# Two transformer layers mixing attention and retention, with dense and routed feed-forward

A Trainium2 kernel in Tile, and a series of changes to it. Each change is traced through the code, then its result is given.

Weight chunks arrive by `nc.sync.dma_start`, are split into a high part and a residual (`WH`, `WL`), and `mm3` sums three matmul products in PSUM. In `mixer`, attention and then retention run as generators that `pump` advances one step between projection matmuls. Projections evacuate through the low banks given by `bank(n)`, while `retention` uses `self.ps[3:5]` for scores, `self.ps[5:7]` for outputs and `self.ps[7]` for the first transposed keys and later the variances. The retention loop forms decayed scores per head, and gates and squares per head pair; the variances become reciprocal roots by `OP.pow`, and a 0/1 selector matmul spreads them over the channels. Semaphores derived from the recorded reads and writes of each buffer order the engines.

## The inputs

The reference program's inputs, by name, type and shape:

~~~text
x: float32 [1, 512, 1024]
ln_emb_g: float32 [1024]
ln_emb_b: float32 [1024]
w_in: float32 [2, 1024, 4864]
b_gate: float32 [2, 2048]
sink_logits: float32 [2, 8]
decay_fwd: float32 [2, 8]
decay_bwd: float32 [2, 8]
w_o_attn: float32 [2, 512, 1024]
w_o_ret: float32 [2, 512, 1024]
w_out: float32 [2, 1024, 1024]
ln1_g: float32 [2, 1024]
ln1_b: float32 [2, 1024]
ffn_w1: float32 [1, 1024, 2816]
ffn_w3: float32 [1, 1024, 2816]
ffn_w2: float32 [1, 2816, 1024]
router_w: float32 [1, 1024, 8]
router_b: float32 [1, 8]
moe_w1: float32 [1, 8, 1024, 1408]
moe_w3: float32 [1, 8, 1024, 1408]
moe_w2: float32 [1, 8, 1408, 1024]
ln2_g: float32 [2, 1024]
ln2_b: float32 [2, 1024]
~~~

## The kernel

This version passes the check below. Parts that the changes do not touch are left out, as marked.

~~~python
import numpy as np
import concourse.bass as bass
import concourse.tile as tile
from concourse import mybir
F32 = mybir.dt.float32
F32R = mybir.dt.float32r
BF = mybir.dt.bfloat16
I32 = mybir.dt.int32
AF = mybir.ActivationFunctionType
OP = mybir.AluOpType
AX = mybir.AxisListType
S, D, DEPTH, T = 512, 1024, 2, 4
KT = D // 128
NE = 8
FE = 1408
NF = FE // 128
IN_ORDER = (0, 1, 2, 5, 6, 7, 8, 9, 10, 3, 4) + tuple(range(11, 19))
FSUB = ((0, 4), (4, 8), (8, 11))
MIX_CHUNKS = 27
FF_CHUNKS = NF + 6
ALPHA = (2 * DEPTH) ** 0.25
EPS = 1e-5
KSCALE = 32 ** -0.5
RAWS = 2
BIG = 1.0e30
POOL_COLS = 1024
ARMS = (0, 128, 256, 384, 448, 512)
def _kpm(w):
    k = w.shape[0] // 128
    return w.reshape(k, 128, w.shape[1]).transpose(1, 0, 2).reshape(128, -1)
def _head_perm():
    idx = []
    for i in range(4):
        idx += list(range(64 * i, 64 * i + 64)) + list(range(64 * (i + 4), 64 * (i + 4) + 64))
    return np.array(idx)
def _ff_chunks(w1, w3, w2):
    out = []
    for f in range(NF):
        c = slice(128 * f, 128 * f + 128)
        a = np.stack([w1[:, c], w3[:, c]], 1).reshape(D, 256)
        out.append(_kpm(a))
# ... lines 42 to 55 left out
def chunk_widths():
    mix = [2048] * MIX_CHUNKS
    ff = [2048] * NF + [512 * (b - a) for _ in range(2) for a, b in FSUB]
    return mix + ff * 2 + mix + ff * NE
def pack(inp):
# ... lines 61 to 63 left out
    for h in range(2):
        c = slice(FE * h, FE * h + FE)
        parts += _ff_chunks(g['ffn_w1'][0][:, c], g['ffn_w3'][0][:, c], g['ffn_w2'][0][c])
    parts += _mix_chunks(g['w_in'][1], g['w_o_attn'][1], g['w_o_ret'][1], g['w_out'][1])
# ... lines 68 to 76 left out
                          np.stack([g['decay_fwd'], g['decay_bwd']], 1).ravel(),
                          g['router_b'].ravel()])[None, :]
    return {'x': np.ascontiguousarray(g['x'][0]), 'wts': wts, 'lnv': lnv, 'bg': bg, 'rw': rw,
            'row': np.ascontiguousarray(row), 'cst': constants()}
CST = {}
def constants():
    p = np.arange(128)[:, None].astype(np.float64)
    cols, off = [], 0
    def add(name, a):
        nonlocal off
        a = np.asarray(a, np.float32)
        CST[name] = (off, a.shape[1])
        cols.append(a)
        off += a.shape[1]
    add('ident', np.eye(128))
    z = np.zeros((128, 30))
    z[:64, 14] = 1 / 64
    z[64:, 15] = 1 / 64
    add('zone', z)
    sel = np.zeros((128, 16))
    for r in range(16):
        sel[r, r] = 1
        sel[32 + r, r] = 1
    add('sel', sel)
    qs = np.zeros((128, 4))
    for i in range(4):
        qs[:64, i] = 2.0 ** (i + 1)
        qs[64:, i] = 2.0 ** (i + 5)
    add('qs', qs)
    add('misc', np.concatenate([np.full((128, 1), -0.5), np.full((128, 1), EPS), p, 127 - p], 1))
    add('sel4', p // 32 == np.arange(4)[None, :])
    add('iota8', np.tile(np.arange(8.0), (128, 4)))
    add('tri', (p < np.arange(128)[None, :]))
    add('tokid', np.concatenate([np.concatenate([p, p * 0 + 128.0 * t, p * 0 + 1], 1) for t in range(4)], 1))
    add('dump', 512 + p + 128 * np.arange(4)[None, :])
    q = np.arange(128)[:, None]
    kj = np.arange(384)[None, :]
    dist = np.abs(q - kj + 128)
    add('dist', np.where(dist <= 128, -8.0 * dist, -BIG))
    mm = np.arange(128)[None, :]
    add('dF', np.maximum(mm - p, 0))
    add('dB', np.maximum(p - mm, 0))
    add('mF', mm >= p)
    add('mB', p > mm)
# ... lines 121 to 123 left out
    add('iota', np.tile(np.arange(512.0) + 1, (128, 1)))
    return np.ascontiguousarray(np.concatenate(cols, 1))
constants()
CW = sum(n for _, n in CST.values())
PERSIST = ('ident', 'zone', 'sel', 'qs', 'misc', 'sel4', 'iota8', 'tri', 'tokid', 'dump')
PW = sum(CST[n][1] for n in PERSIST)
class Kern:
# ... lines 131 to 140 left out
    def alloc(self, p, ps, dr):
        t = lambda n, s, d=F32: p.tile([128] + s, d, name=n)
# ... lines 143 to 151 left out
        self.mv = self.sm[:, 304:312].rearrange("p (t c) -> p t c", t=4)
        self.ve, self.rs = self.sm[:, 312:316], self.sm[:, 316:320]
        self.ps = [ps.tile([128, 512], F32, name=f'ps{i}') for i in range(8)]
        self.xd = dr.tile([S, D], F32, name='xd')
        self.pk = [dr.tile([256, S], F32, name=f'pk{j}') for j in range(4)]
        self.acc = [dr.tile([2 * S, 512], F32, name=f'acc{h}') for h in range(2)]
        a, r = self.A, self.RA
        self.VR = a[:, 0:2048].rearrange("p (t c) -> p t c", t=4)
        self.G = a[:, 2048:6144].rearrange("p (d i s) -> p d i s", d=2, i=4)
        self.GR = a[:, 0:4096].rearrange("p (m s) -> p m s", m=8)
        self.GA = a[:, 6144:10240].rearrange("p (m s) -> p m s", m=8)
        self.X = a[:, 6144:10240].rearrange("p (t c) -> p t c", t=4)
        self.TMP = a[:, 10240:17920]
        self.QP = r[:, 0:4096].rearrange("p (h s) -> p h s", h=8)
        self.KP = r[:, 4096:8192].rearrange("p (h s) -> p h s", h=8)
        self.ATH = r[:, 8192:10240].rearrange("p (i s) -> p i s", i=4)
        self.ATL = r[:, 10240:12288].rearrange("p (i s) -> p i s", i=4)
        self.QT = [r[:, 12288:12800], r[:, 12800:13312]]
        self.HH = r[:, 0:NF * 512].rearrange("p (f s) -> p f s", f=NF)
        self.HL = r[:, NF * 512:2 * NF * 512].rearrange("p (f s) -> p f s", f=NF)
# ... lines 172 to 186 left out
        self.RWP = r[:, 12288:13312].rearrange("p (k m) -> p k m", k=KT)
    def cs(self, name):
        o, n = CST[name]
        return self.cst[:, o:o + n]
    def load_const(self, dst, first, last):
        o = CST[first][0]
        n = CST[last][0] + CST[last][1] - o
        self.nc.sync.dma_start(dst[:, 0:n], self.cst_d[:, o:o + n])
    def raw_of(self, i):
        if i < self.moe0:
            return self.RAW[i % RAWS]
        return self.RAW2[(i - self.moe0) % len(self.RAW2)]
    def w_dma_to(self, n):
        while self.dma_next <= min(n, len(self.widths) - 1):
            i = self.dma_next
            w = self.widths[i]
            src = bass.AP(tensor=self.wts.tensor, offset=self.wts.offset + self.offs[i], ap=[[w, 128], [1, w]])
            if i == 0:
                for a in (0, 1024):
                    self.nc.sync.dma_start(self.raw_of(i)[:, a:a + 1024], src[:, a:a + 1024])
            else:
                self.nc.sync.dma_start(self.raw_of(i)[:, :w], src)
            self.dma_next += 1
    def w_split(self, i, pool=0):
# ... lines 211 to 215 left out
        for a in range(0, w, c):
            b = min(w, a + c)
            self.nc.scalar.copy(h[:, a:b], raw[:, a:b])
            m = max(a, min(b, w - pool))
            if m > a:
                self.nc.vector.tensor_sub(l[:, a:m], raw[:, a:m], h[:, a:m])
            if b > m:
                self.nc.gpsimd.tensor_sub(l[:, m:b], raw[:, m:b], h[:, m:b])
    def w_begin(self, i, pool=0):
        self.w_split(i + 1, pool)
        self.w_dma_to(i + 1 + self.depth)
    def w_view(self, i, k):
        w = self.widths[i]
        return (self.WH[i % 2][:, :w].rearrange("p (k c) -> p k c", k=k),
                self.WL[i % 2][:, :w].rearrange("p (k c) -> p k c", k=k))
    def mm3(self, out, ah, al, bh, bl, first, last):
        mm = self.nc.tensor.matmul
        mm(out, ah, bh, start=first, stop=False)
        mm(out, ah, bl, start=False, stop=False)
        mm(out, al, bh, start=False, stop=last)
    def bank(self, n):
        b = self.ps[self.bank_i % n]
        self.bank_i += 1
        return b
    def pump(self):
        while self.side:
            try:
                next(self.side[0])
                return
            except StopIteration:
                self.side.pop(0)
    def drain_side(self):
        while self.side:
            self.pump()
    def split_out(self, hi, lo, src):
        self.nc.scalar.copy(hi, src)
        self.nc.vector.tensor_sub(lo, src, hi)
    def ln_load(self, i, dst=None):
        dst = self.TMP if dst is None else dst
        self.ln_g, self.ln_b = dst[:, 0:1024], dst[:, 1024:2048]
        for j, o in ((2 * i, self.ln_g), (2 * i + 1, self.ln_b)):
            src = bass.AP(tensor=self.lnv.tensor, offset=self.lnv.offset + j * D, ap=[[0, 128], [1, D]])
            self.nc.sync.dma_start(o, src)
    def ln_stats(self, t, h):
        st = self.sm[:, 16 * t + 6 * h:16 * t + 6 * h + 6]
        self.nc.vector.bn_stats(st, self.X[:, t, 512 * h:512 * h + 512])
    def ln_prep(self, t, n=1):
        nc = self.nc
        for j in range(t, t + n):
            nc.vector.bn_aggr(self.mv[:, j, :], self.sm[:, 16 * j:16 * j + 12])
        nc.gpsimd.tensor_scalar(self.ve[:, t:t + n], self.mv[:, t:t + n, 1], EPS, None, op0=OP.add)
        nc.gpsimd.tensor_tensor(self.rs[:, t:t + n], self.ve[:, t:t + n], self.cs('misc')[:, 0:1].to_broadcast([128, n]), OP.pow)
    def ln_nm(self, t):
        self.nc.vector.scalar_tensor_tensor(self.ve[:, t:t + 1], self.mv[:, t, 0:1], -1.0, self.rs[:, t:t + 1],
                                            op0=OP.mult, op1=OP.mult)
    def ln_main(self, t, how='vv', w=512, nm_done=False):
        nc = self.nc
        mu, rs, nm = self.mv[:, t, 0:1], self.rs[:, t:t + 1], self.ve[:, t:t + 1]
# ... lines 274 to 286 left out
    def x_transpose(self, t, banks):
        nc = self.nc
        ident = self.cs('ident')
        for h in range(2):
            b = banks[h]
            for k in range(4):
                nc.tensor.transpose(b[:, 128 * k:128 * k + 128], self.X[:, t, 512 * h + 128 * k:512 * h + 128 * k + 128], ident)
            self.split_out(self.XH[:, 4 * h:4 * h + 4, 128 * t:128 * t + 128],
                           self.XL[:, 4 * h:4 * h + 4, 128 * t:128 * t + 128], b.rearrange("p (k c) -> p k c", k=4))
    def x_spill(self, t):
        self.nc.sync.dma_start(self.xd[128 * t:128 * t + 128, :], self.X[:, t, :])
    def wst(self, i, m, b, tk=slice(0, S), mid=()):
        wh, wl = self.w_view(i, KT)
        c = slice(128 * m, 128 * m + 128)
        for k in range(KT):
            self.mm3(b[:, tk], wh[:, k, c], wl[:, k, c], self.XH[:, k, tk], self.XL[:, k, tk], k == 0, k == KT - 1)
            if k in mid:
                self.pump()
    def proj(self, i, nb, evac, mid=()):
        self.w_begin(i)
        for m in range(2):
            b = self.bank(nb)
            self.wst(i, m, b, mid=mid)
            evac(m, b)
            self.pump()
    def head(self, c0, ev0, ev1):
        bk = [self.ps[4 + j] for j in range(4)]
        lo, hi = slice(0, 256), slice(256, 512)
        for m in range(2):
            self.wst(c0, m, bk[m], lo)
        yield
        self.w_begin(c0)
        yield
        for m in range(2):
            self.wst(c0 + 1, m, bk[2 + m], lo)
        yield
        for n, ev in ((0, ev0), (1, ev1)):
            for m in range(2):
                self.wst(c0 + n, m, bk[2 * n + m], hi)
                if ev is ev0 or ev is ev1:
                    ev(m, bk[2 * n + m])
            if n == 0:
                self.w_begin(c0 + 1)
    def setup(self):
# ... lines 331 to 344 left out
        n = 2 * 8 + 2 * 2 * 8 + 8
        nc.sync.dma_start(self.rowt, bass.AP(tensor=self.row_d.tensor, offset=self.row_d.offset, ap=[[0, 128], [1, n]]))
        self.sink = self.rowt[:, 0:16]
        self.rb = self.rowt[:, 48:56]
# ... lines 349 to 352 left out
    def log_sigmoid(self):
# ... lines 354 to 356 left out
        ab, u, den, z, z2, acc = (w[:, j, :] for j in range(6))
        g = nc.gpsimd
        nc.scalar.activation(ab, d, AF.Abs)
        nc.scalar.activation(u, ab, AF.Exp, scale=-1.0)
# ... lines 361 to 376 left out
        g.tensor_tensor(t, self.lg.rearrange("p (a b) -> p a b", b=4),
                        self.cs('sel4')[:, None, :].to_broadcast([128, 8, 4]), OP.mult)
        g.tensor_add(t[:, :, 0:2], t[:, :, 0:2], t[:, :, 2:4])
        g.tensor_add(self.lgq[:, :, None], t[:, :, 0:1], t[:, :, 1:2])
    def emb(self, head):
        def trans(t, j):
            self.x_transpose(t, self.ps[2 * j:2 * j + 2])
            self.x_spill(t)
# ... lines 385 to 389 left out
        self.ln_nm(1)
        self.ln_main(0, 'avp', nm_done=True)
        self.ln_main(1, 'avp', nm_done=True)
        self.w_split(0, POOL_COLS)
        self.w_dma_to(RAWS)
# ... lines 395 to 402 left out
        self.ln_main(2, 'ap')
        self.ln_main(3, 'av')
        next(head)
        trans(2, 0)
# ... lines 407 to 410 left out
    def attention(self, l):
        nc = self.nc
        tm = self.TMP
        P = [[tm[:, 1024 + 400 * (2 * s + g):1424 + 400 * (2 * s + g)] for g in range(2)] for s in range(3)]
        PT = [[tm[:, 3424 + 384 * (2 * s + g):3808 + 384 * (2 * s + g)] for g in range(2)] for s in range(2)]
        dist = tm[:, 4960:5344]
        ident = self.cs('ident')
        units = [(i, n) for i in range(4) for n in range(4)]
        sb, tb, obs = self.ps[3:5], self.ps[5:7], (self.ps[2], self.ps[7])
        vt = self.ps[5]
        for t in range(4):
            nc.tensor.transpose(vt[:, 128 * t:128 * t + 128], self.vat[:, 128 * t:128 * t + 128], ident)
        nc.vector.tensor_copy(self.VA.rearrange("p t c -> p (t c)"), vt)
        def keys(n):
            return max(n - 1, 0), min(n + 1, 3)
        def cols(u, g):
            o = 256 + 4 * (2 * (u % 2) + g)
            return (self.sm[:, o + j:o + j + 1] for j in range(4))
        def scores(u):
            i, n = units[u]
            j0, j1 = keys(n)
            w = 128 * (j1 - j0 + 1)
            c0 = 128 * (j0 - n + 1)
            qs, ks = slice(128 * n, 128 * n + 128), slice(128 * j0, 128 * j0 + w)
            for g in range(2):
                h = 4 * g + i
                r = slice(64 * g, 64 * g + 64)
                nc.tensor.matmul(sb[g][:, :w], self.QP[:, h, qs], self.KP[:, g, ks], start=True, stop=False)
                nc.tensor.matmul(sb[g][:, :w], self.QP[r, h, qs], self.KP[r, 2, ks], start=False, stop=True)
            for g in range(2):
                h = 4 * g + i
                p = P[u % 3][g]
                sk = self.sink[:, 8 * l + h:8 * l + h + 1]
                mx, ng, sm, ri = cols(u, g)
                nc.gpsimd.tensor_copy(p[:, 0:1], sk)
                nc.vector.tensor_tensor_reduce(p[:, 1:1 + w], sb[g][:, :w], dist[:, c0:c0 + w],
                                               0.125 * 2.0 ** -(h + 1), sk, OP.add, OP.max, mx)
                nc.vector.tensor_scalar(ng, mx, -1.0, None, op0=OP.mult)
                nc.scalar.activation(p[:, :1 + w], p[:, :1 + w], AF.Exp, bias=ng, accum_out=sm)
        def normalise(u):
            j0, j1 = keys(units[u][1])
            w = 128 * (j1 - j0 + 1)
            for g in range(2):
                mx, ng, sm, ri = cols(u, g)
                nc.vector.reciprocal(ri, sm)
            for g in range(2):
                mx, ng, sm, ri = cols(u, g)
                p = P[u % 3][g]
                nc.vector.tensor_scalar(p[:, 1:1 + w], p[:, 1:1 + w], ri, None, op0=OP.mult)
        def trans(u):
# ... lines 461 to 463 left out
            for g in range(2):
                for j in range(j1 - j0 + 1):
                    nc.tensor.transpose(tb[g][:, 128 * j:128 * j + 128], P[u % 3][g][:, 1 + 128 * j:129 + 128 * j], ident)
            nc.scalar.copy(PT[u % 2][0][:, :w], tb[0][:, :w])
            nc.vector.tensor_copy(PT[u % 2][1][:, :w], tb[1][:, :w])
        def av(u):
            i, n = units[u]
            j0, j1 = keys(n)
            ob = obs[i % 2]
            for j in range(j0, j1 + 1):
                for g in range(2):
                    nc.tensor.matmul(ob[64 * g:64 * g + 64, 128 * n:128 * n + 128],
                                     self.VA[:, j, 64 * g:64 * g + 64],
                                     PT[u % 2][g][:, 128 * (j - j0):128 * (j - j0) + 128],
                                     start=(j == j0), stop=(j == j1))
            if n == 3:
                self.split_out(self.ATH[:, i, :], self.ATL[:, i, :], ob)
        U = len(units)
        for s in range(U + 3):
            if 1 <= s <= U:
                normalise(s - 1)
            if s >= 3:
                av(s - 3)
            if 2 <= s <= U + 1:
                trans(s - 2)
            if s < U:
                scores(s)
            yield
    def ret_tiles(self):
        tm = self.TMP
        self.r_cst = tm[:, 0:512].rearrange("p (a d s) -> p a d s", a=2, d=2)
        self.r_tab = tm[:, 512:2560].rearrange("p (h d s) -> p h d s", h=8, d=2)
        self.r_w = [tm[:, 2560 + 1024 * j:3584 + 1024 * j].rearrange("p (c d s) -> p c d s", c=4, d=2) for j in range(2)]
        self.r_k = tm[:, 2560:3584].rearrange("p (m s) -> p m s", m=2)
        self.r_qd = tm[:, 3584:4096].rearrange("p (m d s) -> p m d s", m=2, d=2)
        self.r_c2 = tm[:, 4096:4480]
        self.r_kd = tm[:, 4480:4496].rearrange("p (d h) -> p d h", d=2)
        self.r_gc = tm[:, 4496:4500].rearrange("p (d m) -> p d m", d=2)
        self.r_q = tm[:, 4608:6144].rearrange("p (m d c s) -> p m d c s", m=2, d=2, c=3)
        self.r_st = tm[:, 6144:7680].rearrange("p (d c m s) -> p d c m s", d=2, c=3, m=2)
        self.r_kt = self.A[:, 8192:9728].rearrange("p (d c f) -> p d c f", d=2, c=3)
    def ret_tables(self, l):
# ... lines 506 to 511 left out
        for d in range(2):
            c = 16 * l + 8 * d
            nc.scalar.activation(self.r_kd[:, d, :], self.lg[:, c:c + 8], AF.Exp, scale=self.cs('misc')[:, 3 - d:4 - d])
        nc.scalar.activation(self.r_gc, lgq[:, l], AF.Exp, scale=128.0)
    def ev_qdec(self, m, b):
        for d in range(2):
            x = b[:, 128 - 128 * d:512 - 128 * d].rearrange("p (c s) -> p c s", c=3)
            self.nc.vector.tensor_tensor(self.r_q[:, m, d], x, self.r_qd[:, m, d, None, :].to_broadcast([128, 3, 128]), OP.mult)
    def retention(self, l):
        nc = self.nc
        tm = self.TMP
        sbk, yb, var = self.ps[3:5], self.ps[5:7], self.ps[7]
        zone, ident = self.cs('zone'), self.cs('ident')
        bd = self.r_c2[:, 256:384]
        def scores(h):
            for j in range(4):
                c = slice(128 * j, 128 * j + 128)
                nc.tensor.matmul(sbk[h % 2][:, c], self.KP[:, h, c], self.QP[:, h, c], start=True, stop=True)
            sv = sbk[h % 2].rearrange("p (c s) -> p c s", c=4)
            nc.vector.tensor_tensor(self.r_w[h % 2], sv[:, :, None, :].to_broadcast([128, 4, 2, 128]),
                                    self.r_tab[:, h, None].to_broadcast([128, 4, 2, 128]), OP.mult)
        def av(h):
            g = h % 2
            for j in range(4):
                w = self.r_w[g][:, j].rearrange("p d s -> p (d s)")
                nc.tensor.matmul(yb[j // 2][64 * g:64 * g + 64, 256 * (j % 2):256 * (j % 2) + 256],
                                 self.VR[:, j, 64 * h:64 * h + 64], w, start=j % 2 == 0, stop=False, skip_group_check=True)
        def cross(i):
            r = slice(64 * (i % 2), 64 * (i % 2) + 64)
            for d in range(2):
                for c in range(3):
                    j = c + 1 - d
                    o = 256 * (j % 2) + 128 * d
                    nc.tensor.matmul(yb[j // 2][:, o:o + 128], self.r_st[r, d, c, i // 2, :], self.r_q[r, i // 2, d, c, :],
                                     start=False, stop=True, skip_group_check=True)
        def silu(i):
            sq = tm[:, 512 * i:512 * i + 1024].rearrange("p (d s) -> p d s", d=2)
            for d, eng in ((0, nc.gpsimd), (1, nc.vector)):
                g = self.G[:, d, i, :]
                nc.scalar.activation(sq[:, d, :], g, AF.Sigmoid)
                eng.tensor_tensor(g, g, sq[:, d, :], OP.mult)
        def squares(i):
            sq = tm[:, 512 * i:512 * i + 1024].rearrange("p (d s) -> p d s", d=2)
            for hb in range(2):
                c = slice(256 * hb, 256 * hb + 256)
                y = yb[hb].rearrange("p (c d s) -> p d c s", c=2, d=2)
                nc.scalar.activation(sq[:, :, c].rearrange("p d (c s) -> p d c s", c=2), y, AF.Square)
                g = self.G[:, :, i, c].rearrange("p d (c s) -> p d c s", c=2)
                nc.vector.tensor_tensor(g, g, y, OP.mult)
        def variances(i):
            for d in range(2):
                q = 2 * i + d
                nc.tensor.matmul(var[0:16, :], zone[:, 14 - 2 * q:30 - 2 * q], tm[:, 512 * (i + d):512 * (i + d) + 512],
                                 start=(q == 0), stop=(q == 7))
        def k_trans(m):
            b = self.ps[7 - 2 * m]
            for j in range(4):
                nc.tensor.transpose(b[:, 128 * j:128 * j + 128], self.r_k[:, m, 128 * j:128 * j + 128], ident)
            bv = b.rearrange("p (c h e) -> p c h e", c=4, h=4)
            for d in range(2):
                nc.vector.tensor_tensor(
                    self.r_kt[:, d, :, 128 * m:128 * m + 128].rearrange("p c (h e) -> p c h e", h=4), bv[:, d:d + 3],
                    self.r_kd[:, d, None, 4 * m:4 * m + 4, None].to_broadcast([128, 3, 4, 32]), OP.mult)
        def kv(d, c, b):
            j = c + d
            for i in range(4):
                nc.tensor.matmul(b[64 * (i % 2):64 * (i % 2) + 64, 128 * (i // 2):128 * (i // 2) + 128],
                                 self.r_kt[:, d, c, 64 * i:64 * i + 64], self.VR[:, j, 128 * i:128 * i + 128],
                                 start=True, stop=True)
            nc.vector.tensor_tensor(self.r_st[:, d, c], b.rearrange("p (m s) -> p m s", m=2),
                                    bd[:, None, :].to_broadcast([128, 2, 128]), OP.mult)
        def state(d, c, c0):
            for m in range(2):
                nc.vector.scalar_tensor_tensor(self.r_st[:, d, c, m, :], self.r_st[:, d, c0, m, :], self.r_gc[:, d, m:m + 1],
                                               self.r_st[:, d, c, m, :], op0=OP.mult, op1=OP.add)
        for i in range(4):
            for h in (2 * i, 2 * i + 1):
                for d in range(2):
                    c = 16 * l + 8 * d + h
                    nc.scalar.activation(self.r_tab[:, h, d, :], self.r_cst[:, 0, d, :], AF.Exp, scale=self.lg[:, c:c + 1])
            t = self.r_tab[:, 2 * i:2 * i + 2]
            nc.gpsimd.tensor_tensor(t, t, self.r_cst[:, 1, None].to_broadcast([128, 2, 2, 128]), OP.mult)
            if i % 2:
                yield
        while not self.qk_ready:
            yield
        k_trans(0)
        yield
        k_trans(1)
        yield
        yield
        for c in range(3):
            kv(0, c, sbk[c % 2][:, 0:256])
            kv(1, 2 - c, yb[c % 2][:, 0:256])
            if c:
                state(0, c, c - 1)
                state(1, 2 - c, 3 - c)
            yield
        for s in range(9):
            if s >= 3 and s % 2:
                variances((s - 3) // 2)
            if s < 8:
                scores(s)
            if s >= 1:
                av(s - 1)
                if s % 2 == 0:
                    cross(s // 2 - 1)
                    squares(s // 2 - 1)
                else:
                    silu(s // 2)
            yield
        variances(3)
        v = nc.vector
        v16, vt, rt = tm[0:16, 2560:3072], tm[:, 3072:3136], tm[:, 3136:3200]
        rs = self.QT[0]
        nc.gpsimd.memset(rs[0:64, :].bitcast(F32), 0.0)
        nc.scalar.copy(v16, var[0:16, :])
        yield
        for t in range(4):
            nc.tensor.transpose(var[:, 16 * t:16 * t + 16], v16[:, 128 * t:128 * t + 128], ident[0:16, 0:16])
        v.tensor_scalar(vt, var[:, 0:64], EPS, None, op0=OP.add)
        nc.gpsimd.tensor_tensor(rt, vt, self.cs('misc')[:, 0:1].to_broadcast([128, 64]), OP.pow)
        for _ in range(8):
            yield
        for t in range(4):
            nc.tensor.transpose(var[0:16, 128 * t:128 * t + 128], rt[:, 16 * t:16 * t + 16], ident)
        v.tensor_copy(rs[0:16, :], var[0:16, :])
        v.tensor_sub(rs[32:48, :], var[0:16, :], rs[0:16, :])
        def selector(i):
            o = self.QT[1][0:64, 256 * (i % 2):256 * (i % 2) + 256].rearrange("p (c e) -> p c e", c=4)
            nc.gpsimd.tensor_copy(o, self.cs('sel')[0:64, 4 * i:4 * i + 4, None].to_broadcast([64, 4, 64]))
        selector(0)
        yield
        yield
        bk = [self.ps[5:7], self.ps[3:5]]
        for i in range(5):
            if i < 4:
                if i < 3:
                    selector(i + 1)
                for d in range(2):
                    c = 256 * (i % 2) + 128 * d
                    nc.tensor.matmul(bk[i % 2][d], self.QT[1][0:64, c:c + 128], rs[0:64, :], start=True, stop=True)
            if i >= 1:
                for d in range(2):
                    g = self.G[:, d, i - 1, :]
                    v.tensor_mul(g, g, bk[(i - 1) % 2][d])
                t = self.G[:, 0, i - 1, :]
                nc.gpsimd.tensor_add(t, t, self.G[:, 1, i - 1, :])
                nc.scalar.copy(self.QP[:, 2 * i - 2, :], t)
                nc.gpsimd.tensor_sub(self.KP[:, 2 * i - 2, :], t, self.QP[:, 2 * i - 2, :])
            yield
    def ev_q(self, j):
        nc = self.nc
        qs = self.cs('qs')
        def f(m, b):
            i = 2 * j + m
            for g in range(2):
                a = slice(64 * g, 64 * g + 64)
                z = slice(64 - 64 * g, 128 - 64 * g)
                h = 4 * g + i
                s = qs[a, i:i + 1]
                nc.scalar.activation(self.QP[a, h, :], b[a], AF.Copy, scale=s)
                nc.vector.scalar_tensor_tensor(self.QP[z, h, :], b[a], s, self.QP[a, h, :], op0=OP.mult, op1=OP.subtract)
        return f
    def mixer_head(self, base):
        return self.head(base, self.ev_q(0), self.ev_q(1))
    def mixer(self, l, base, nxt):
        nc = self.nc
        tm = self.TMP
        self.vat = tm[:, 0:512]
        self.VA = tm[:, 512:1024].rearrange("p (t c) -> p t c", t=4)
        self.load_const(tm[:, 4960:5344], 'dist', 'dist')
        cc = base + 2
        def ev_kv(m, b):
            if m == 0:
                for g in range(2):
                    a, z = slice(64 * g, 64 * g + 64), slice(64 - 64 * g, 128 - 64 * g)
                    nc.scalar.copy(self.KP[a, g, :], b[a])
                    nc.scalar.copy(self.KP[z, g, :], b[a])
                    nc.vector.tensor_sub(self.KP[a, 2, :], b[a], self.KP[a, g, :])
            else:
                nc.scalar.copy(self.vat, b)
        self.proj(cc, 3, ev_kv)
        cc += 1
        self.side = [self.attention(l)]
        for j in range(2):
            self.w_begin(cc)
            wh, wl = self.w_view(cc, KT)
            for t in range(4):
                b = self.bank(2)[:, 0:256]
                tk = slice(128 * t, 128 * t + 128)
                for k in range(KT):
                    self.mm3(b, self.XH[:, k, tk], self.XL[:, k, tk], wh[:, k, :], wl[:, k, :], k == 0, k == KT - 1)
                bv = b.rearrange("p (h e) -> p h e", h=4)
                mu = self.sm[:, 272 + 4 * t:276 + 4 * t]
                nc.vector.tensor_reduce(mu, bv, AX.X, OP.add)
                nc.vector.scalar_tensor_tensor(
                    self.VR[:, t, 256 * j:256 * j + 256].rearrange("p (h e) -> p h e", h=4),
                    mu[:, :, None].to_broadcast([128, 4, 64]), -1.0 / 64, bv, op0=OP.mult, op1=OP.add)
                self.pump()
            cc += 1
        for d in range(2):
            for j in range(2):
                def ev_g(m, b, d=d, j=j):
                    nc.vector.tensor_copy(self.G[:, d, 2 * j + m, :], b)
# ... lines 717 to 720 left out
        self.load_const(self.r_c2, 'pos1', 'bd')
        self.load_const(tm[:, 0:512], 'dF', 'mB')
        self.ret_tables(l)
        self.qk_ready = False
        self.side = [self.retention(l)]
        def ev_qk(dst, rep, scale, pk):
            def f(m, b):
                if dst is self.QP:
                    self.ev_qdec(m, b)
                else:
                    nc.scalar.activation(self.r_k[:, m, :], b, AF.Copy, scale=scale)
                hi, lo = self.QT if m == 0 else (tm[:, 6144:6656].bitcast(F32R), tm[:, 6656:7168].bitcast(F32R))
                nc.scalar.activation(hi, b, AF.Copy, scale=scale)
                nc.vector.scalar_tensor_tensor(lo, b, scale, hi, op0=OP.mult, op1=OP.subtract)
# ... lines 735 to 739 left out
            return f
        self.proj(cc, 3, ev_qk(self.QP, (0, 0, 1, 1), 1.0, self.pk[0:2]))
        self.proj(cc + 1, 3, ev_qk(self.KP, (0, 1, 0, 1), KSCALE, self.pk[2:4]))
        cc += 2
        self.qk_ready = True
        self.pump()
        def ev_gate(dst, gi, j):
            def f(m, b):
                q = 2 * j + m
                c = 16 * l + 8 * gi + q
                nc.scalar.activation(dst[:, q, :], b, AF.Sigmoid, bias=self.bg[:, c:c + 1])
            return f
# ... lines 752 to 759 left out
        for j in range(4):
            self.w_begin(cc)
            wh, wl = self.w_view(cc, KT)
            for m in range(2):
                q = 2 * j + m
                c = slice(128 * m, 128 * m + 128)
                ba, br = self.bank(8), self.bank(8)
                for k in range(4):
                    self.mm3(ba, wh[:, k, c], wl[:, k, c], self.ATH[:, k, :], self.ATL[:, k, :], k == 0, k == 3)
                for k in range(4):
                    self.mm3(br, wh[:, 4 + k, c], wl[:, 4 + k, c], self.QP[:, 2 * k, :], self.KP[:, 2 * k, :], k == 0, k == 3)
                t1 = tm[:, 2048 + 1024 * (q % 2):2560 + 1024 * (q % 2)]
                t2 = tm[:, 2560 + 1024 * (q % 2):3072 + 1024 * (q % 2)]
                nc.vector.tensor_mul(t1, self.GA[:, q, :], ba)
                nc.vector.tensor_mul(t2, self.GR[:, q, :], br)
                nc.gpsimd.tensor_add(t1, t1, t2)
                self.split_out(self.XH[:, q, :], self.XL[:, q, :], t1)
            cc += 1
        for t in range(T):
            nc.sync.dma_start(self.X[:, t, :], self.xd[128 * t:128 * t + 128, :])
        def wo_mm(ch, t, b, kh):
            wh, wl = self.w_view(ch, 4)
            tk = slice(128 * t, 128 * t + 128)
            for k in range(4):
                kk = 4 * kh + k
                self.mm3(b, self.XH[:, kk, tk], self.XL[:, kk, tk], wh[:, k, :], wl[:, k, :],
                         kh == 0 and k == 0, kh == 1 and k == 3)
        self.tok_out([(cc, cc + 1), (cc + 2, cc + 3)], wo_mm, True, nxt, spill=l == 1, last=l == 1)
        assert cc + 4 == base + MIX_CHUNKS
    def tok_out(self, groups, mmf, first, nxt=None, spill=False, last=False):
        nc = self.nc
        def add(t, h, b):
            x = self.X[:, t, 512 * h:512 * h + 512]
            if first:
                nc.vector.scalar_tensor_tensor(x, x, ALPHA, b, op0=OP.mult, op1=OP.add)
            else:
                nc.vector.tensor_add(x, x, b)
            if nxt:
                self.ln_stats(t, h)
        def trans(t, j):
            self.x_transpose(t, self.ps[2 * j:2 * j + 2])
            if spill:
                self.x_spill(t)
        for h, chunks in enumerate(groups):
            bk = self.ps[4 * h:4 * h + 4]
            split = nxt and h == 1
            lead = chunks[:-2] if split else chunks
            for n, ch in enumerate(lead):
                self.w_begin(ch)
                for t in range(T):
                    mmf(ch, t, bk[t], n)
                    if n == len(chunks) - 1:
                        add(t, h, bk[t])
            if not split:
                continue
            n, a, b = len(lead), chunks[-2], chunks[-1]
            self.w_begin(a)
            mmf(a, 0, bk[0], n)
            mmf(b, 0, bk[0], n + 1)
            add(0, 1, bk[0])
            self.ln_prep(0)
            self.ln_main(0)
            mmf(a, 1, bk[1], n)
            mmf(b, 1, bk[1], n + 1)
            trans(0, 0)
            add(1, 1, bk[1])
            self.ln_prep(1)
            self.ln_main(1)
            mmf(a, 2, bk[2], n)
            mmf(a, 3, bk[3], n)
            trans(1, 1)
            self.w_begin(b)
            if last:
                self.w_dma_to(self.moe0 + 4)
            mmf(b, 2, bk[2], n + 1)
            add(2, 1, bk[2])
            self.ln_prep(2)
# ... lines 837 to 853 left out
        def ev(m, b):
            if m == 0:
                g = st['g'] = self.FT[f % len(self.FT)][:, :n]
                nc.scalar.activation(g, b[:, :n], AF.Silu)
            else:
                g = st['g']
                nc.vector.tensor_mul(g, g, b[:, :n])
                self.split_out(self.HH[:, f, :n], self.HL[:, f, :n], g)
        return ev
    def zero_dump(self):
        z = self.TMP[:, 4928:5440]
        self.nc.gpsimd.memset(z, 0.0)
        for h in range(2):
            dv = self.acc[h][S:2 * S, :].rearrange("(r p) c -> p r c", p=128)
            self.nc.gpsimd.dma_start(dv, z[:, None, :].to_broadcast([128, 4, 512]))
    def ff_head(self, base):
        self.FT = [self.TMP[:, 2048 + 512 * j:2560 + 512 * j] for j in range(4)]
        return self.head(base, self.ev_ff(0), self.ev_ff(1))
# ... lines 872 to 880 left out
            def mmf(ch, t, b, n):
                a, z = FSUB[n]
                wh, wl = self.w_view(ch, z - a)
                tk = slice(128 * t, 128 * t + 128)
                for f in range(a, z):
                    self.mm3(b, self.HH[:, f, tk], self.HL[:, f, tk], wh[:, f - a, :], wl[:, f - a, :],
                             f == 0, f == NF - 1)
# ... lines 888 to 916 left out
    def routing(self):
# ... lines 918 to 936 left out
        AB = self.AB
# ... lines 938 to 972 left out
    def one_hots(self, e, eng):
        for t in range(4):
            eng.tensor_scalar(self.OHS[:, t, :], self.iota, self.rkm[:, t, e:e + 1], None, op0=OP.is_equal)
    def list_mm(self, e, b, c0, c1):
        for c in range(4):
            for t in range(4):
                self.nc.tensor.matmul(b[:, 6 * c + c0:6 * c + c1], self.OHS[:, t, 128 * c:128 * c + 128],
                                      self.TID[:, e, t, c0:c1], start=t == 0, stop=t == 3)
# ... lines 981 to 994 left out
    def list_gate(self, e, b):
        bv = b[:, 0:24].rearrange("p (c w) -> p c w", c=4)
        o = 4 * (e % 2)
        self.nc.vector.tensor_reduce(self.GS[:, o:o + 4], bv[:, :, 3:6], AX.X, OP.add)
    def gather(self, e, c):
        o = 4 * (e % 2) + c
        self.nc.gpsimd.indirect_dma_start(
            out=self.XG[:, c, :], out_offset=None, in_=self.xd[:, :],
            in_offset=bass.IndirectOffsetOnAxis(ap=self.LST[:, o:o + 1], axis=0))
    def gathers(self, e):
        nc, tc = self.nc, self.tc
        pool = mybir.EngineType.Pool
        val = nc.values_load(self.CAT[0:1, e:e + 1], engines=(pool,), min_val=0, max_val=len(ARMS) - 1)
        for k in tc.Switch({pool: val}, len(ARMS)):
            for c in range(1, -(-ARMS[k] // 128)):
                self.gather(e, c)
# ... lines 1011 to 1033 left out
    def next_list(self, e, b):
        if e + 1 < NE:
            self.list_mm(e + 1, b, 0, 6)
            self.list_tok(e + 1, b)
            self.list_gate(e + 1, b)
            self.gather(e + 1, 0)
            self.gathers(e + 1)
# ... lines 1041 to 1121 left out
    def g_transpose(self, a, z):
        nc = self.nc
        j = a // 4
        b = self.ps[3 + j % 2]
        for i in range(z - a):
            nc.tensor.transpose(b[:, 128 * i:128 * i + 128], self.GT[j % 2][:, 128 * i:128 * i + 128], self.cs('ident'))
        bv = b[:, :128 * (z - a)].rearrange("p (i s) -> p i s", i=z - a)
        self.split_out(self.HH[:, a:z, 0:128], self.HL[:, a:z, 0:128], bv)
# ... lines 1130 to 1141 left out
    def acc_init(self, t0, eng):
        nc = self.nc
        for t in (t0, t0 + 1):
            x = self.X[:, t, :]
            eng.mul(x, x, ALPHA)
            for h in range(2):
                nc.sync.dma_start(self.acc[h][128 * t:128 * t + 128, :], x[:, 512 * h:512 * h + 512])
# ... lines 1149 to 1160 left out
    def final_load(self, h):
        for t in range(T):
            self.nc.sync.dma_start(self.XG[:, t, 512 * h:512 * h + 512], self.acc[h][128 * t:128 * t + 128, :])
    def final_stats(self, h):
        for t in range(T):
            self.ln_stats(t, h)
# ... lines 1167 to 1170 left out
        def right(t):
            x = self.X[:, t, z]
            nc.scalar.activation(x, x, AF.Identity, bias=nm[:, t:t + 1], scale=rs[:, t:t + 1])
            g.tensor_mul(x, x, self.ln_g[:, z])
            g.tensor_add(x, x, self.ln_b[:, z])
            if t == T - 1:
                nc.scalar.dma_start(self.out[128 * t:128 * t + 128, z], x)
        def left(t):
            x, mu, r = self.X[:, t, a], mv[:, t, 0:1], rs[:, t:t + 1]
            v.scalar_tensor_tensor(x, x, mu, self.ln_g[:, a], op0=OP.subtract, op1=OP.mult)
            v.scalar_tensor_tensor(x, x, r, self.ln_b[:, a], op0=OP.mult, op1=OP.add)
            if t == T - 1:
                nc.sync.dma_start(self.out[128 * t:128 * t + 128, a], x)
            else:
                nc.sync.dma_start(self.out[128 * t:128 * t + 128, :], self.X[:, t, :])
# ... lines 1186 to 1202 left out
    def place_slots(self, nch):
        for c in range(nch):
            self.nc.gpsimd.tensor_scalar(self.XH[:, c, :], self.iota, self.sm[:, 296 + c:297 + c], None, op0=OP.is_equal)
# ... lines 1206 to 1220 left out
        def add(t):
            x = self.X[:, t, 512:1024]
            nc.vector.tensor_add(x, x, bt[t])
# ... lines 1224 to 1233 left out
    def router_wrap(self):
        r = self.router_head()
        yield from r
def build(tc, args):
    with tc.tile_pool(name='sb', bufs=1) as p, \
            tc.tile_pool(name='ps', bufs=1, space=bass.MemoryType.PSUM) as ps, \
            tc.tile_pool(name='dr', bufs=1, space=bass.MemoryType.DRAM) as dr, \
            tc.manual_schedule():
        k = Kern(tc, args)
        k.alloc(p, ps, dr)
        k.body()
_NAMES = ('x', 'wts', 'lnv', 'bg', 'rw', 'row', 'cst')
def kernel(**inputs):
# ... lines 1247 to 1251 left out
    for name in _NAMES:
        a = packed[name]
        arrays[f"in_{name}_dram"] = a
        args.append(nc.dram_tensor(f"in_{name}_dram", a.shape, mybir.dt.from_np(a.dtype), kind="ExternalInput").ap())
    out = nc.dram_tensor("out_0_dram", (S, D), F32, kind="ExternalOutput").ap()
# ... lines 1257 to 1261 left out
~~~

## The check

Each version is built for the chip and then run in the instruction-level simulator with its race detector on. The run must end, and the outputs must be finite and agree with the reference within bounds. A version can fail by a data race (a PSUM bank conflict among them), a semaphore race, a deadlock, NaN or inf, wrong values, a read of memory that it has not written, or a refusal by the build. The simulator fills memory that was never written with NaN and refuses most reads of bytes that still belong to an earlier tile. Tile gives a tile its slot at its first write; tiles of one tag take their slots in the order in which the code first writes them, while other ready work may be reordered; a deadlock over slots is found when the kernel is built.

## Change 1, to the kernel above

~~~diff
--- before.py
+++ after.py
@@ -607,29 +607,34 @@
                 state(0, c, c - 1)
                 state(1, 2 - c, 3 - c)
             yield
-        for s in range(9):
-            if s >= 3 and s % 2:
-                variances((s - 3) // 2)
-            if s < 8:
-                scores(s)
-            if s >= 1:
-                av(s - 1)
-                if s % 2 == 0:
-                    cross(s // 2 - 1)
-                    squares(s // 2 - 1)
-                else:
-                    silu(s // 2)
+        for i in range(4):
+            scores(2 * i)
+            scores(2 * i + 1)
+            if i:
+                variances(i - 1)
+            silu(i)
             yield
+            av(i)
+            cross(i)
+            squares(i)
+            yield
+        yield
         variances(3)
         v = nc.vector
-        v16, vt, rt = tm[0:16, 2560:3072], tm[:, 3072:3136], tm[:, 3136:3200]
+        v16, vt, rt = tm[:, 2560:3072], tm[:, 3072:3136], tm[:, 3136:3200]
         rs = self.QT[0]
-        nc.gpsimd.memset(rs[0:64, :].bitcast(F32), 0.0)
-        nc.scalar.copy(v16, var[0:16, :])
+        vb = (var, sbk[0])
+        nc.gpsimd.memset(rs.bitcast(F32), 0.0)
+        for d in range(2):
+            r = slice(32 * d, 32 * d + 8)
+            nc.scalar.copy(v16[r, :], var[r, :])
         yield
-        for t in range(4):
-            nc.tensor.transpose(var[:, 16 * t:16 * t + 16], v16[:, 128 * t:128 * t + 128], ident[0:16, 0:16])
-        v.tensor_scalar(vt, var[:, 0:64], EPS, None, op0=OP.add)
+        for d in range(2):
+            r = slice(32 * d, 32 * d + 8)
+            for t in range(4):
+                nc.tensor.transpose(vb[d][:, 8 * t:8 * t + 8], v16[r, 128 * t:128 * t + 128], ident[r, r])
+            v.tensor_scalar(vt.rearrange("p (t c) -> p t c", t=4)[:, :, 8 * d:8 * d + 8],
+                            vb[d][:, 0:32].rearrange("p (t c) -> p t c", t=4), EPS, None, op0=OP.add)
         nc.gpsimd.tensor_tensor(rt, vt, self.cs('misc')[:, 0:1].to_broadcast([128, 64]), OP.pow)
         for _ in range(8):
             yield
~~~

The change regroups the `retention` loop into four passes of two heads, calling `av(i)` once per pass, and copies and transposes the variances from rows 0:8 and 32:40 of `var`. Two things are to be checked: whether the four `av(i)` calls accumulate all eight heads into `yb`, and whether `variances` writes the rows of `var` that the new copies into `v16` read.

`av(h)` sets `g = h % 2` and serves one head: `self.VR[:, j, 64 * h:64 * h + 64]` with `self.r_w[g]`, into partitions 64g to 64g+64 of `yb`. The new loop calls it with i = 0 to 3, while `scores(2 * i)` and `scores(2 * i + 1)` have filled `r_w` with heads 2i and 2i+1. `av` never takes the values of heads 4 to 7, and `av(1)` pairs head 1's values with head 3's weights. These are wrong numbers, but finite ones.

`variances` still writes `var[0:16, :]`, at rows 4i+2d and 4i+2d+1. The copies take rows 0:8 and 32:40. `var` is `self.ps[7]`, where `k_trans(0)` transposed scaled keys over all 128 partitions, so rows 32:40 hold keys of both signs. They reach the upper 8 of each 16 `vt` columns; `EPS` of 1e-5 leaves keys below -1e-5 negative, and `OP.pow` with -0.5 turns them into NaN. The next transposes carry them into rows 8:16 of `var[0:16, :]`, which `v.tensor_copy(rs[0:16, :], var[0:16, :])` reads before any output can be compared.

Verdict: it produces NaN or inf.

Result: the version produced NaN or inf.

~~~text
NonfiniteError: ps7_84 has 2037 nan elements, 24.86572265625%
~~~

## Change 2, to the kernel above

~~~diff
--- before.py
+++ after.py
@@ -95,8 +95,9 @@
     add('zone', z)
     sel = np.zeros((128, 16))
     for r in range(16):
-        sel[r, r] = 1
-        sel[32 + r, r] = 1
+        i, d, half = r // 4, r // 2 % 2, r % 2
+        sel[8 * d + 2 * i + half, r] = 1
+        sel[32 + 8 * d + 2 * i + half, r] = 1
     add('sel', sel)
     qs = np.zeros((128, 4))
     for i in range(4):
@@ -434,9 +435,8 @@
             qs, ks = slice(128 * n, 128 * n + 128), slice(128 * j0, 128 * j0 + w)
             for g in range(2):
                 h = 4 * g + i
-                r = slice(64 * g, 64 * g + 64)
                 nc.tensor.matmul(sb[g][:, :w], self.QP[:, h, qs], self.KP[:, g, ks], start=True, stop=False)
-                nc.tensor.matmul(sb[g][:, :w], self.QP[r, h, qs], self.KP[r, 2, ks], start=False, stop=True)
+                nc.tensor.matmul(sb[g][:, :w], self.QP[:, h, qs], self.KP[:, 2 + g, ks], start=False, stop=True)
             for g in range(2):
                 h = 4 * g + i
                 p = P[u % 3][g]
@@ -530,12 +530,13 @@
             sv = sbk[h % 2].rearrange("p (c s) -> p c s", c=4)
             nc.vector.tensor_tensor(self.r_w[h % 2], sv[:, :, None, :].to_broadcast([128, 4, 2, 128]),
                                     self.r_tab[:, h, None].to_broadcast([128, 4, 2, 128]), OP.mult)
-        def av(h):
-            g = h % 2
+        def av(i):
             for j in range(4):
-                w = self.r_w[g][:, j].rearrange("p d s -> p (d s)")
-                nc.tensor.matmul(yb[j // 2][64 * g:64 * g + 64, 256 * (j % 2):256 * (j % 2) + 256],
-                                 self.VR[:, j, 64 * h:64 * h + 64], w, start=j % 2 == 0, stop=False, skip_group_check=True)
+                for g in range(2):
+                    h = 2 * i + g
+                    w = self.r_w[g][:, j].rearrange("p d s -> p (d s)")
+                    nc.tensor.matmul(yb[j // 2][64 * g:64 * g + 64, 256 * (j % 2):256 * (j % 2) + 256],
+                                     self.VR[:, j, 64 * h:64 * h + 64], w, start=j % 2 == 0, stop=False, skip_group_check=True)
         def cross(i):
             r = slice(64 * (i % 2), 64 * (i % 2) + 64)
             for d in range(2):
@@ -560,9 +561,8 @@
                 nc.vector.tensor_tensor(g, g, y, OP.mult)
         def variances(i):
             for d in range(2):
-                q = 2 * i + d
-                nc.tensor.matmul(var[0:16, :], zone[:, 14 - 2 * q:30 - 2 * q], tm[:, 512 * (i + d):512 * (i + d) + 512],
-                                 start=(q == 0), stop=(q == 7))
+                nc.tensor.matmul(var[32 * d:32 * d + 8, :], zone[:, 14 - 2 * i:22 - 2 * i], tm[:, 512 * (i + d):512 * (i + d) + 512],
+                                 start=(i == 0), stop=(i == 3))
         def k_trans(m):
             b = self.ps[7 - 2 * m]
             for j in range(4):
@@ -607,29 +607,34 @@
                 state(0, c, c - 1)
                 state(1, 2 - c, 3 - c)
             yield
-        for s in range(9):
-            if s >= 3 and s % 2:
-                variances((s - 3) // 2)
-            if s < 8:
-                scores(s)
-            if s >= 1:
-                av(s - 1)
-                if s % 2 == 0:
-                    cross(s // 2 - 1)
-                    squares(s // 2 - 1)
-                else:
-                    silu(s // 2)
+        for i in range(4):
+            scores(2 * i)
+            scores(2 * i + 1)
+            if i:
+                variances(i - 1)
+            silu(i)
             yield
+            av(i)
+            cross(i)
+            squares(i)
+            yield
+        yield
         variances(3)
         v = nc.vector
-        v16, vt, rt = tm[0:16, 2560:3072], tm[:, 3072:3136], tm[:, 3136:3200]
+        v16, vt, rt = tm[:, 2560:3072], tm[:, 3072:3136], tm[:, 3136:3200]
         rs = self.QT[0]
-        nc.gpsimd.memset(rs[0:64, :].bitcast(F32), 0.0)
-        nc.scalar.copy(v16, var[0:16, :])
+        vb = (var, sbk[0])
+        nc.gpsimd.memset(rs.bitcast(F32), 0.0)
+        for d in range(2):
+            r = slice(32 * d, 32 * d + 8)
+            nc.scalar.copy(v16[r, :], var[r, :])
         yield
-        for t in range(4):
-            nc.tensor.transpose(var[:, 16 * t:16 * t + 16], v16[:, 128 * t:128 * t + 128], ident[0:16, 0:16])
-        v.tensor_scalar(vt, var[:, 0:64], EPS, None, op0=OP.add)
+        for d in range(2):
+            r = slice(32 * d, 32 * d + 8)
+            for t in range(4):
+                nc.tensor.transpose(vb[d][:, 8 * t:8 * t + 8], v16[r, 128 * t:128 * t + 128], ident[r, r])
+            v.tensor_scalar(vt.rearrange("p (t c) -> p t c", t=4)[:, :, 8 * d:8 * d + 8],
+                            vb[d][:, 0:32].rearrange("p (t c) -> p t c", t=4), EPS, None, op0=OP.add)
         nc.gpsimd.tensor_tensor(rt, vt, self.cs('misc')[:, 0:1].to_broadcast([128, 64]), OP.pow)
         for _ in range(8):
             yield
@@ -638,8 +643,8 @@
         v.tensor_copy(rs[0:16, :], var[0:16, :])
         v.tensor_sub(rs[32:48, :], var[0:16, :], rs[0:16, :])
         def selector(i):
-            o = self.QT[1][0:64, 256 * (i % 2):256 * (i % 2) + 256].rearrange("p (c e) -> p c e", c=4)
-            nc.gpsimd.tensor_copy(o, self.cs('sel')[0:64, 4 * i:4 * i + 4, None].to_broadcast([64, 4, 64]))
+            o = self.QT[1][:, 256 * (i % 2):256 * (i % 2) + 256].rearrange("p (c e) -> p c e", c=4)
+            nc.gpsimd.tensor_copy(o, self.cs('sel')[:, 4 * i:4 * i + 4, None].to_broadcast([128, 4, 64]))
         selector(0)
         yield
         yield
@@ -650,7 +655,7 @@
                     selector(i + 1)
                 for d in range(2):
                     c = 256 * (i % 2) + 128 * d
-                    nc.tensor.matmul(bk[i % 2][d], self.QT[1][0:64, c:c + 128], rs[0:64, :], start=True, stop=True)
+                    nc.tensor.matmul(bk[i % 2][d], self.QT[1][:, c:c + 128], rs, start=True, stop=True)
             if i >= 1:
                 for d in range(2):
                     g = self.G[:, d, i - 1, :]
@@ -688,7 +693,8 @@
                     a, z = slice(64 * g, 64 * g + 64), slice(64 - 64 * g, 128 - 64 * g)
                     nc.scalar.copy(self.KP[a, g, :], b[a])
                     nc.scalar.copy(self.KP[z, g, :], b[a])
-                    nc.vector.tensor_sub(self.KP[a, 2, :], b[a], self.KP[a, g, :])
+                    nc.vector.tensor_sub(self.KP[a, 2 + g, :], b[a], self.KP[a, g, :])
+                    nc.vector.tensor_sub(self.KP[z, 2 + g, :], b[a], self.KP[a, g, :])
             else:
                 nc.scalar.copy(self.vat, b)
         self.proj(cc, 3, ev_kv)
~~~

The change regroups `retention` by head pairs, moves variance rows to 0:8 and 32:40, reorders `sel`, and widens the selector and attention residual matmuls to 128 partitions. Two things are to be checked: whether the row order from `variances` through `v16`, `vt` and `rs` matches `sel`, and whether `silu(i)` overwrites `tm` only after `scores(2 * i + 1)` and `variances(i - 1)` have read it.

`variances(i)` takes `zone[:, 14 - 2 * i:22 - 2 * i]`, so zone columns 14 and 15 land on rows 2i and 2i+1 of `var[32 * d:32 * d + 8, :]`. The two groups lie in quadrants 0 and 1; by the Trainium skill's PSUM page a start clears only quadrants it writes, so neither disturbs the other. The transposes move row 2i+half into `vt` column 16t+8d+2i+half, filling all 64 columns. `rs` row 8d+2i+half and its residual at 32 more then meet `sel` rows of the same numbers in column r = 4i+2d+half, which `selector(i)` reads. The orders match.

`silu(i)` writes `tm` columns 512i to 512i+1024. `r_tab` heads 2i and 2i+1 end at 512i+1024, and `variances(i - 1)` reads 512(i-1) to 512(i+1). All three readers are written before `silu(i)`, so the recorded accesses order each overwrite.

`av(i)` takes heads 2i and 2i+1 from both `r_w` buffers into separate partition halves of `yb`, so a start in one half leaves the other alone. In attention, `KP` slots 2 and 3 are written on both halves; the 128-row product adds only the residual-by-residual term.

Verdict: it passes the check.

Result: the version passed the check.

## Change 3, on top of change 2

~~~diff
--- before.py
+++ after.py
@@ -655,7 +655,7 @@
                     selector(i + 1)
                 for d in range(2):
                     c = 256 * (i % 2) + 128 * d
-                    nc.tensor.matmul(bk[i % 2][d], self.QT[1][:, c:c + 128], rs, start=True, stop=True)
+                    nc.tensor.matmul(bk[i % 2][d], self.QT[1][0:64, c:c + 128], rs[0:64, :], start=True, stop=True)
             if i >= 1:
                 for d in range(2):
                     g = self.G[:, d, i - 1, :]
~~~

The change narrows the matmul that broadcasts `rs` through the selector from 128 contraction partitions to partitions 0:64 of `self.QT[1]` and `rs`. Two things are to be checked: whether every row of `rs` and `sel` that contributes to the product lies in partitions 0:64, and whether partitions 0:64 of both operands are fully written before the matmul reads them.

In the version it starts from, `sel` is set at `sel[8 * d + 2 * i + half, r]` and at the same row plus 32. With d and half at most 1 and i at most 3, the rows are 0 to 15 and 32 to 47. `rs` is cleared whole by `nc.gpsimd.memset(rs.bitcast(F32), 0.0)`, then receives `rs[0:16, :]` and `rs[32:48, :]`. Partitions 64:128 therefore held zero in both operands, and dropping them removes only zero terms.

The memset covers all 512 columns of `rs`, and the two vector writes follow on rows inside 0:64. `selector(i)` writes all 128 partitions of 256 columns, starting at 256 * (i % 2). The matmul reads 128 columns from c = 256 * (i % 2) + 128 * d, inside that half, with d = 0 or 1. `selector(0)` stands before the loop and `selector(i + 1)` one pass ahead in the other half, so recorded accesses place every write before its matmul. Partitions 0:64 are fully written, and the sum is unchanged.

Verdict: it passes the check.

Result: the version passed the check.

## Change 4, to the kernel above

~~~diff
--- before.py
+++ after.py
@@ -560,9 +560,8 @@
                 nc.vector.tensor_tensor(g, g, y, OP.mult)
         def variances(i):
             for d in range(2):
-                q = 2 * i + d
-                nc.tensor.matmul(var[0:16, :], zone[:, 14 - 2 * q:30 - 2 * q], tm[:, 512 * (i + d):512 * (i + d) + 512],
-                                 start=(q == 0), stop=(q == 7))
+                nc.tensor.matmul(var[32 * d:32 * d + 8, :], zone[:, 14 - 2 * i:22 - 2 * i], tm[:, 512 * (i + d):512 * (i + d) + 512],
+                                 start=(i == 0), stop=(i == 3))
         def k_trans(m):
             b = self.ps[7 - 2 * m]
             for j in range(4):
@@ -650,7 +649,7 @@
                     selector(i + 1)
                 for d in range(2):
                     c = 256 * (i % 2) + 128 * d
-                    nc.tensor.matmul(bk[i % 2][d], self.QT[1][0:64, c:c + 128], rs[0:64, :], start=True, stop=True)
+                    nc.tensor.matmul(bk[i % 2][d], self.QT[1][:, c:c + 128], rs, start=True, stop=True)
             if i >= 1:
                 for d in range(2):
                     g = self.G[:, d, i - 1, :]
@@ -688,7 +687,8 @@
                     a, z = slice(64 * g, 64 * g + 64), slice(64 - 64 * g, 128 - 64 * g)
                     nc.scalar.copy(self.KP[a, g, :], b[a])
                     nc.scalar.copy(self.KP[z, g, :], b[a])
-                    nc.vector.tensor_sub(self.KP[a, 2, :], b[a], self.KP[a, g, :])
+                    nc.vector.tensor_sub(self.KP[a, 2 + g, :], b[a], self.KP[a, g, :])
+                    nc.vector.tensor_sub(self.KP[z, 2 + g, :], b[a], self.KP[a, g, :])
             else:
                 nc.scalar.copy(self.vat, b)
         self.proj(cc, 3, ev_kv)
~~~

The change places the variances at `var[32 * d:32 * d + 8, :]`, widens the selector matmul to 128 partitions, and stores key residuals per group in `KP[:, 2 + g, :]`. Two things are to be checked: whether `var[0:16, :]` holds all sixteen variance rows when the copy into `v16` reads it, and whether partitions 64:128 of `self.QT[1]` and `rs` add nothing to the selector product.

`variances(i)` now puts d = 0 in rows 0:8 and d = 1 in rows 32:40 of `var`, which is `self.ps[7]`. `nc.scalar.copy(v16, var[0:16, :])` still takes rows 0:16. `k_trans(0)` had transposed scaled keys over all 128 partitions of that bank, and the Trainium skill's PSUM page says inactive partitions of a written quadrant keep their data. Rows 8:16 are thus keys of both signs. They become the upper 8 of each 16 `vt` columns; `EPS` of 1e-5 leaves those below -1e-5 negative and `OP.pow` with -0.5 makes them NaN. The transposes return them to rows 8:16 of `var[0:16, :]`, which `v.tensor_copy(rs[0:16, :], var[0:16, :])` reads.

`rs[0:64, :]` alone is cleared and `selector` fills partitions 0:64, so 64:128 keep the `hi` and `lo` that `ev_qk` left, and the widened matmul adds their product. That is finite and comes after the read of `var`. Attention also reads group 0's residual at `KP[64:128, 2, :]` for group 1, earlier but again finite.

Verdict: it produces NaN or inf.

Result: the version produced NaN or inf.

~~~text
NonfiniteError: ps7_84 has 2089 nan elements, 25.50048828125%
~~~

## Change 5, on top of change 2

~~~diff
--- before.py
+++ after.py
@@ -643,8 +643,8 @@
         v.tensor_copy(rs[0:16, :], var[0:16, :])
         v.tensor_sub(rs[32:48, :], var[0:16, :], rs[0:16, :])
         def selector(i):
-            o = self.QT[1][:, 256 * (i % 2):256 * (i % 2) + 256].rearrange("p (c e) -> p c e", c=4)
-            nc.gpsimd.tensor_copy(o, self.cs('sel')[:, 4 * i:4 * i + 4, None].to_broadcast([128, 4, 64]))
+            o = self.QT[1][0:64, 256 * (i % 2):256 * (i % 2) + 256].rearrange("p (c e) -> p c e", c=4)
+            nc.gpsimd.tensor_copy(o, self.cs('sel')[0:64, 4 * i:4 * i + 4, None].to_broadcast([64, 4, 64]))
         selector(0)
         yield
         yield
~~~

The change makes `selector` write only partitions 0:64 of `self.QT[1]`, while the matmul that follows still contracts `self.QT[1]` and `rs` over 128 partitions. Two things are to be checked: whether partitions 64:128 of `self.QT[1]` hold written, finite values when the matmul reads them, and whether `rs[64:128, :]` is zero at that time.

For m = 0, `ev_qk` takes `hi, lo = self.QT`, and its `scalar_tensor_tensor` writes `lo`, which is `self.QT[1]`, on all 128 partitions and 512 columns. The value is a scaled key minus its rounded copy, a finite number. `mixer` sets `self.qk_ready = True` after both projections, and `retention` yields until then, so this write is issued before any selector. The matmul reads 128 columns from c = 256 * (i % 2) + 128 * d, which stays within 0:512. Partitions 64:128 of `self.QT[1]` are written and finite.

In the version it starts from, `nc.gpsimd.memset(rs.bitcast(F32), 0.0)` clears all 128 partitions of `rs`. The later writes go to `rs[0:16, :]` and `rs[32:48, :]`, so `rs[64:128, :]` is zero. A finite residual times zero adds zero for each of those 64 partitions.

The nonzero rows of `sel` are 0 to 15 and 32 to 47, all inside the 64 rows that `selector` still copies, so the product keeps its value.

Verdict: it passes the check.

Result: the version passed the check.
